# A change to a kernel

A Trainium2 kernel in raw Bass. Each change is traced through the code before it is run; then its result is given, and at the end why.

## The inputs

From the reference program:

~~~python
D_MODEL = 1024
BATCH = 1
SEQ = 512
DEPTH = 1
DEC_BATCH = 1
DEC_SEQ = 32
PAST_LEN = 128
CHUNK = 64
QBLOCK = 128
EPS = 1e-6
NEG_INF = -1e30
A_HEADS = 8
A_HEAD_DIM = 64
A_WIDTH = A_HEADS * A_HEAD_DIM
DECAY_LORA = 64
AAA_LORA = 64
GATE_LORA = 160
A_COLS = 3 * A_WIDTH + DECAY_LORA + AAA_LORA + GATE_LORA
GN_EPS = 64e-5
SPLIT_A = (A_WIDTH, 2 * A_WIDTH, 3 * A_WIDTH, 3 * A_WIDTH + DECAY_LORA,
           3 * A_WIDTH + DECAY_LORA + AAA_LORA)
B_HEADS = 4
B_HEAD_DIM = 64
B_VDIM = 2 * B_HEAD_DIM
B_QK_WIDTH = B_HEADS * 2 * B_HEAD_DIM
B_V_WIDTH = B_HEADS * B_VDIM
B_COLS = 2 * B_QK_WIDTH + B_V_WIDTH
GATE_COLS = 2 * D_MODEL
N_IN = A_COLS + B_COLS + GATE_COLS
SPLIT_IN = (A_COLS, A_COLS + B_QK_WIDTH, A_COLS + 2 * B_QK_WIDTH, A_COLS + B_COLS)
D_FF = ((8 * D_MODEL + 3 * 256 - 1) // (3 * 256)) * 256
kernel_name = 'rwkv7_diffattn_gated_streaming_encoder'
~~~

The reference program's inputs, by name, type and shape:

~~~text
x_prompt: float32 [1, 512, 1024]
x_sample: float32 [1, 32, 1024]
cache_k: float32 [1, 1, 128, 4, 2, 64]
cache_v: float32 [1, 1, 128, 4, 128]
state_wkv: float32 [1, 1, 8, 64, 64]
state_shift: float32 [1, 1, 1, 1824]
norm_mix_pre: float32 [1, 1024]
norm_mix_post: float32 [1, 1024]
norm_ffn_pre: float32 [1, 1024]
norm_ffn_post: float32 [1, 1024]
w_in: float32 [1, 1024, 5408]
b_gate: float32 [1, 2048]
rwkv_mu: float32 [1, 1824]
rwkv_w0: float32 [1, 512]
rwkv_w2: float32 [1, 64, 512]
rwkv_a0: float32 [1, 512]
rwkv_a2: float32 [1, 64, 512]
rwkv_g2: float32 [1, 160, 512]
rwkv_k_k: float32 [1, 512]
rwkv_k_a: float32 [1, 512]
rwkv_r_k: float32 [1, 8, 64]
rwkv_ln_w: float32 [1, 512]
rwkv_ln_b: float32 [1, 512]
diff_lq1: float32 [1, 64]
diff_lk1: float32 [1, 64]
diff_lq2: float32 [1, 64]
diff_lk2: float32 [1, 64]
diff_subln: float32 [1, 128]
w_out_a: float32 [1, 512, 1024]
w_out_b: float32 [1, 512, 1024]
w_o: float32 [1, 1024, 1024]
w_ffn_in: float32 [1, 1024, 5632]
w_ffn_out: float32 [1, 2816, 1024]
~~~

## The kernel

This version passes the check below. Parts that the changes do not touch are left out, as marked.

~~~python
import math
from contextlib import ExitStack
import numpy as np
import concourse.bass as bass
from concourse import mybir
ALU = mybir.AluOpType
ACT = mybir.ActivationFunctionType
AX = mybir.AxisListType
F32 = mybir.dt.float32
F32R = mybir.dt.float32r
P = 128
D = 1024
KT = D // P
SEQ, DEC, PAST = 512, 32, 128
TOK = SEQ + DEC
HALF = TOK // 2
J = TOK + 1
JS = SEQ + 1
CHUNK = 64
NCH = SEQ // CHUNK
EPS = 1e-6
NEG = -1e30
AH, AD = 8, 64
AW = AH * AD
CT = AW // P
GATE_LORA = 160
A_COLS = 3 * AW + 64 + 64 + GATE_LORA
GN_EPS = 64e-5
BH, BD_, BV = 4, 64, 128
BW = BH * BV
N_IN = A_COLS + 3 * BW + 2 * D
D_FF = ((8 * D + 3 * 256 - 1) // (3 * 256)) * 256
FT = D_FF // P
LAM_INIT = 0.8 - 0.6 * math.exp(0.0)
SCALE = BD_ ** -0.5
DECAY = math.exp(-0.5)
LEVELS = [2, 4, 8, 16, 32]
TILES = [(t * P, P) for t in range(SEQ // P)] + [(SEQ, DEC)]
NT = len(TILES)
SAMPLE = NT - 1
NC = 15
CCOL = [min(P * i, A_COLS - P) for i in range(NC)]
# ... lines 43 to 45 left out
PV_N = PV_BG + 2 * KT
K_ID, K_SC = 0, P
K_M0 = K_SC + 2 * P
K_LV = K_M0 + P
K_BD = K_LV + len(LEVELS) * 64
K_I64 = K_BD + P
K_SCAN = K_I64 + 64
K_N = K_SCAN + J
# ... lines 54 to 71 left out
DENSE = [("qkv", i) for i in range(12)] + [("c", i) for i in range(NC)]
DENSE += [(k, i) for k in ("gB", "gA", "outB", "outA", "wo") for i in range(8)]
FFN_BLOCK0 = len(DENSE)
DENSE += [(("ug", "uv")[i % 2], i // 2) for i in range(2 * FT)]
DENSE += [("down", i) for i in range(8)]
BLOCK = {d: n for n, d in enumerate(DENSE)}
DOWN_PARTS = [(0, 8), (8, 7), (15, 7)]
UNITS, SEGS = [], []
for _kind, _i in DENSE:
    if _kind in ("outA", "outB"):
        if _i % 2 == 0:
            UNITS.append((_kind, _i // 2, 0))
        SEGS.append((len(UNITS) - 1, _kind, _i))
    elif _kind == "down":
        for _p in range(3):
            UNITS.append((_kind, _i, _p))
            SEGS.append((len(UNITS) - 1, _kind, _i))
    else:
        UNITS.append((_kind, _i, 0))
        SEGS.append((len(UNITS) - 1, _kind, _i))
UNIT_END = {u: max(n for n, s in enumerate(SEGS) if s[0] == u) + 1 for u in range(len(UNITS))}
BLOCK_END = {d: max(n for n, s in enumerate(SEGS) if s[1:] == d) + 1 for d in DENSE}
UNIT_OF = {}
for _n, _s in enumerate(SEGS):
    UNIT_OF.setdefault(_s[1:], []).append((_s[0], _n))
FFN_UNIT0 = UNIT_OF[("ug", 0)][0][0]
FFN_SEG0 = UNIT_OF[("ug", 0)][0][1]
DOWN_UNIT0 = UNIT_OF[("down", 0)][0][0]
WKV = [(t, g) for t in range(NT) for g in range(2)]
def levels(t):
    return range(len(LEVELS) if t < SAMPLE else len(LEVELS) - 1)
def schedule():
    def dense(kind, i, part=0, parts=1):
        return ("dense", kind, i, part, parts)
    def skew(n, *stages):
        return [(st, i - k) for i in range(n + len(stages) - 1) for k, st in enumerate(stages) if 0 <= i - k < n]
    def first_pair(steps, blocks):
        halves = [("dense", *d, hf, BY_TOKENS) for hf in range(2) for d in blocks]
        return steps[:-2] + halves[:1] + steps[-2:-1] + halves[1:2] + steps[-1:] + halves[2:]
    s = first_pair(skew(NT, "normA", "normB"), [("qkv", 0), ("qkv", 1)]) + [("params",)]
    s += [dense("qkv", i) for i in range(2, 12)]
    s += [("cache",)] + [("kvtok", t) for t in range(NT)]
    pieces = [dense("c", i, p, 4) for i in range(NC) for p in range(4)]
    heads = [(t, h) for t in range(NT) for h in range(BH)]
    s += [("attS", *heads[0]), ("attC", *heads[0]), ("attS", *heads[1])]
    left = 0
    for i, th in enumerate(heads):
        s += pieces[:1] + [("attP", *th)] + pieces[1:2]
        if i + 2 < len(heads):
            s += [("attC", *heads[i + 1]), ("attS", *heads[i + 2])]
        elif i + 1 < len(heads):
            s += [("attC", *heads[i + 1])]
        s += pieces[2:3] + [("attO", *th)]
        pieces = pieces[3:]
        while left < NC and (left + 1) * 4 <= (i + 1) * 3 - 3:
            s += [("shift", left)]
            left += 1
    s += pieces + [("oscale",)] + [("shift", i) for i in range(left, NC)]
    gates = [dense(k, i) for k in ("gB", "gA") for i in range(8)]
    quarters = [dense("gB", 2, p, 4) for p in range(4)]
    s += gates[:1] + [("lora",)] + gates[1:2]
    for st in skew(NT, "oA", "ofin"):
        s += [st]
        if st[0] == "ofin":
            s += quarters[:1]
            quarters = quarters[1:]
    s += [("ksquare", c) for c in range(CT)] + gates[3:4] + [("shiftout",)]
    gates = gates[4:]
    s += [("knorm", 0), ("knorm", 1)] + gates[:1] + [("knorm", 2), ("knorm", 3)] + gates[1:3]
    s += [("krsqrt",), ("rwA", 0)] + gates[3:4] + [("rwA", 1), ("rwB", 0)] + gates[4:6] + [("rw2", 0)]
    gates = gates[6:]
    for c in range(1, CT):
        s += gates[:1] + ([("rwA", c + 1)] if c + 1 < CT else []) + [("rwB", c)] + gates[1:2] + [("rw2", c)]
        gates = gates[2:]
    fill = [dense("outB", i, p, 2) for i in range(8) for p in range(2)]
    def filler(n):
        out, fill[:n] = fill[:n], []
        return out
    for t in range(NT):
        s += [("init",)] if t == SAMPLE else []
        if t == 0:
# ... lines 153 to 160 left out
        for lv in levels(t):
            for st in ("wm", "wd", "wt"):
                s += [(st, lv, t, g) for g in range(2)]
            s += [("yfin", t - 1, lv)] if t and lv < 2 else []
            s += [("init0",)] if (t, lv) == (0, 1) else []
            s += filler(1) if t == SAMPLE else []
        for st in ("wu", "ef", "chain0", "q", "ya"):
            s += [("w", st, t, g) for g in range(2)]
        s += filler(1)
        for st in ("yb",) + (("chain1",) if t < SAMPLE else ()):
            s += [("w", st, t, g) for g in range(2)]
        if t >= SAMPLE - 1:
            s += [("final", t, g) for g in range(2)]
    for st in ("ymean", "yvar", "yfin"):
        s += [(st, SAMPLE, g) for g in range(2)]
        s += filler(1)
    s += [("ysplit", c) for c in range(CT)] + filler(len(fill))
    s += [dense("outA", i) for i in range(8)]
    for r, kind in enumerate(("wo", "down")):
        for i in range(8):
            s += [dense(kind, i)] + ([("ztok", r, i - 1)] if i else [])
        s += [("ztok", r, 7), ("zS", r)]
        s += first_pair(skew(NT, "zA0", "zB", "zC"), [("ug", 0), ("uv", 0)]) + [("ffn",)] if r == 0 else [("zA1", t) for t in range(NT)]
    return s
BY_TOKENS = -2
SCHEDULE = schedule()
def fills(step):
    k = step[0]
    if k == "params":
        return ["pv"]
    if k in ("normB", "zC"):
        return ["n0", "n1"]
    if k == "cache":
        return ["ck"]
    if k == "kvtok":
        return ["k", "v"]
    if k == "attS":
        return ["s0", "s1"]
    if k == "attP":
        return ["pt"]
    if k in ("ofin", "attO"):
        return ["o"]
    if k == "shiftout":
        return ["s"]
    if k == "knorm":
        return ["q0", "q1"]
    if k == "rwA":
        return ["w0", "w1", "a0", "a1"]
    if k == "rw2":
        return ["b0", "b1"]
    if k == "init":
        return ["s"]
    if k == "w":
        return {"tok": ["t0", "t1"], "sb": ["b0", "b1"], "sk": ["k0", "k1"], "ya": [], "gv": ["gv"], "x0": ["x"], "wu": ["wu"],
                "ef": ["e0", "e1"] if step[2] < SAMPLE else ["e0"], "chain0": ["c"], "chain1": ["c"],
                "q": ["q"], "yb": ["y"]}[step[1]]
    if k in ("wm", "wd", "wt"):
        return [k[1]]
    if k == "final":
        return ["f"]
    if k in ("ymean", "yvar"):
        return ["m"]
# ... lines 223 to 227 left out
FILL = {}
# ... lines 229 to 231 left out
def encoder_kernel(nc, i_, o_):
# ... lines 233 to 235 left out
    def sb(name, shape, dt=F32, at=ctx):
        return at.enter_context(nc.sbuf_tensor(name, shape, dt))
    def sem(name):
        return ctx.enter_context(nc.semaphore(name))
# ... lines 240 to 245 left out
    ident = sb("ident", [P, P])
    ssq = sb("ssq", [P, NT])
    rms = sb("rms", [P, NT])
    rstd = sb("rstd", [P, NT])
    zsq = sb("zsq", [P, NT, KT])
    cst = sb("cst", [P, K_N], at=phase2)
    pv_rows = sb("pv_rows", [PV_N, P], at=phase2)
# ... lines 253 to 259 left out
    C = sb("C", [P, NC, J + 1], at=phase2)
# ... lines 261 to 267 left out
    X = sb("X", [P, 2, 4, P], at=phase2)
    XT = sb("XT", [P, 2, 4, P], at=phase2)
# ... lines 270 to 273 left out
    o_lo = sb("o_lo", [P, BH, TOK], F32R, at=phase2)
    xs = sb("xs", [P, NT, D], at=region)
    xn = sb("xn", [P, 2, D], at=region)
    region.close()
    qkv = sb("qkv", [P, 12, TOK], at=region)
    vtok = sb("vtok", [P, NT, BW], at=region)
    otok = sb("otok", [P, NT, BW], at=region)
    kout = sb("kout", [P, 2, BW], at=region)
    ck_in = sb("ck_in", [P, BW], at=region)
# ... lines 283 to 290 left out
    arec = sb("arec", [P, 4], at=region)
    ossq = sb("ossq", [P, NT * BH], at=region)
    orms = sb("orms", [P, NT * BH], at=region)
    orst = sb("orst", [P, NT * BH], at=region)
    subln = sb("subln", [P, BV], at=region)
    probs = qkv[:, 8:12, :].rearrange("p a t -> p (a t)")[:, 0:4 * BW].rearrange("p (b n t) -> p b n t", b=2, n=2)
    region.close()
    AR = sb("AR", [P, CT, 2, J], at=region)
# ... lines 299 to 318 left out
    S = sb("S", [P, FT, 2, TOK], F32R)
    x1 = sb("x1", [P, NT, D])
    z = sb("z", [P, NT, D])
    zT = sb("zT", [P, TOK])
    gain2 = sb("gain2", [P, D])
# ... lines 324 to 327 left out
    dps = [ctx.enter_context(nc.psum_tensor(f"dense{i}", [P, 2, 512], F32)) for i in range(2)]
    side = [ctx.enter_context(nc.psum_tensor(f"side{i}", [P, 512], F32)) for i in range(4)]
# ... lines 330 to 336 left out
    vch, ach = sem("vector_chain"), sem("scalar_chain")
    stored = sem("stored")
    kout_stored = [sem(f"kout_stored{i}") for i in range(2)]
    names = """ident_loaded x_sq x_normed x_hi cst_loaded small_loaded att_loaded gain_loaded lam_prod lam_exp
        params_done smax sattn o_rms o_scaled o_hi_done last_done shifted lora_a kinv shift_set rw_w rw_kk ksq ksqrt
        rw_g rw_p rw_gm rw_e2 rw_bo rw_done zeroed init_loaded xt_init x_upd st_bd
        y_sq y_hi_done y_done mixed mix_hi mix_done gain_used x1_loaded gain2_loaded z_sq z_sum zrms zres xrms xnorm z_hi
        f_tanh f_hi f_lo"""
    s_ = {n: sem(n) for n in names.split()}
    x_sems = [sem(f"x_loaded{t}") for t in range(NT)]
    def bank(step, f):
        return side[FILL[(step, f)] % 4]
    def open_bank(pe, step, f):
        n = FILL[(step, f)]
        if n >= 4:
            pe.wait_ge(drained[n % 4], n // 4)
        return side[n % 4]
    def full_bank(eng, step, f):
        n = FILL[(step, f)]
        eng.wait_ge(filled, n + 1)
        return side[n % 4]
    def drain_sem(step, f):
        return drained[FILL[(step, f)] % 4]
    def landed(eng, step, f):
        n = FILL[(step, f)]
        eng.wait_ge(drained[n % 4], n // 4 + 1)
    def block_full(eng, d):
        eng.wait_ge(seg_done, BLOCK_END[d])
        return dps[BLOCK[d] % 2]
    def block_sem(d):
        return dense_read[BLOCK[d] % 2]
    def block_landed(eng, d):
        eng.wait_ge(dense_read[BLOCK[d] % 2], BLOCK[d] // 2 + 1)
    class Chain:
        def __init__(self, eng, s):
            self.eng, self.s, self.count = eng, s, {}
        def __call__(self, ins):
            self.mark(ins, self.s, "")
        def mark(self, ins, s, name):
            self.count[name] = self.count.get(name, 0) + 1
            ins.then_inc(s, 1)
            self.eng.wait_ge(s, self.count[name])
    def x_rows(t):
        return i_["x_prompt"][0, t * P:(t + 1) * P, :] if t < SAMPLE else i_["x_sample"][0, :, :]
    def y_rows(t):
        return o_["y_prompt"][0, t * P:(t + 1) * P, :] if t < SAMPLE else o_["y_sample"][0, :, :]
    w_in = i_["w_in"][0].rearrange("(k p) n -> p k n", p=P)
    w_oa = i_["w_out_a"][0].rearrange("(k p) n -> p k n", p=P)
# ... lines 385 to 387 left out
    w_fo = i_["w_ffn_out"][0].rearrange("(k p) n -> p k n", p=P)
    COL0 = {"qkv": A_COLS, "gB": A_COLS + 3 * BW + D, "gA": A_COLS + 3 * BW}
    block = ctx.enter_context(nc.Block())
    def st_count(t, ch, g):
        return 4 * t + 2 * ch + g + 1
    def key_tiles(t):
        return [(kt * P, P) for kt in range(t + 1)] if t < SAMPLE else [(0, PAST), (PAST, DEC)]
    def chunks(t):
        return [(c, CHUNK) for c in range(2)] if t < SAMPLE else [(0, DEC)]
    def first(t):
        return TILES[t][0] if t < SAMPLE else JS
    N_SMALL, N_ATT = 16, 7
    @block.sync
    def _(sp):
        def rows(ap2, r0, n):
            sp.dma_start(pv_rows[r0:r0 + n, :], ap2).then_inc(s_["small_loaded"], 16)
        def load_parameters():
            sp.dma_start(cst[:, :], i_["cst"][:, :]).then_inc(s_["cst_loaded"], 16)
            for ap1, r0 in ((i_["state_shift"][0, 0, 0], PV_SHIFT), (i_["rwkv_mu"][0], PV_MU)):
                rows(ap1[0:14 * P].rearrange("(r c) -> r c", c=P), r0, 14)
                rows(ap1[A_COLS - P:A_COLS].rearrange("(r c) -> r c", c=P), r0 + 14, 1)
            for name, r0, n in (("rwkv_w0", PV_W0, 4), ("rwkv_a0", PV_A0, 4), ("rwkv_k_k", PV_KK, 4), ("rwkv_k_a", PV_KA, 4),
                                ("rwkv_ln_w", PV_LNW, 4), ("rwkv_ln_b", PV_LNB, 4), ("b_gate", PV_BG, 16)):
                rows(i_[name][0].rearrange("(r c) -> r c", c=P), r0, n)
            rows(i_["rwkv_r_k"][0].rearrange("(r a) c -> r (a c)", a=2), PV_RK, 4)
            sp.dma_start(wa2[0:64, :], i_["rwkv_w2"][0]).then_inc(s_["small_loaded"], 16)
# ... lines 414 to 420 left out
            sp.dma_start(subln[:, :], i_["diff_subln"][0].partition_broadcast(P)).then_inc(s_["att_loaded"], 16)
        for t in range(NT):
            sp.dma_start(xs[0:TILES[t][1], t, :], x_rows(t)).then_inc(x_sems[t], 16)
            if t == 0:
                sp.dma_start(gain[:, :], i_["norm_mix_pre"][0].partition_broadcast(P)).then_inc(s_["gain_loaded"], 16)
        for u, (kind, n, part) in enumerate(UNITS):
# ... lines 427 to 429 left out
            if FFN_UNIT0 <= u < DOWN_UNIT0:
                if u == FFN_UNIT0:
                    with sp.Fori(0, FT) as f:
                        for k in range(2):
                            s2 = (FFN_UNIT0 + k) % 2
# ... lines 435 to 440 left out
            dst = w_raw[:, slot, :]
            if kind in ("qkv", "gA", "gB", "c"):
                c0 = CCOL[n] if kind == "c" else COL0[kind] + n * P
                sp.dma_start(dst.rearrange("p (k n) -> p k n", k=KT), w_in[:, :, c0:c0 + P]).then_inc(raw_loaded[slot], 16)
# ... lines 445 to 451 left out
            else:
                k0, kn = DOWN_PARTS[part]
                sp.dma_start(dst[:, 0:kn * P].rearrange("p (k n) -> p k n", k=kn),
                             w_fo[:, k0:k0 + kn, n * P:(n + 1) * P]).then_inc(raw_loaded[slot], 16)
    @block.gpsimd
    def _(pool):
        def split(slot):
            nc.gpsimd.tensor_scalar(w_hi[:, slot, :], w_raw[:, slot, :], 1.0, 0.0, ALU.mult, ALU.add).then_inc(hi_split, 1)
        def split_lo(slot):
            nc.gpsimd.tensor_tensor(w_lo[:, slot, :], w_raw[:, slot, :], w_hi[:, slot, :].bitcast(F32),
                                    ALU.subtract).then_inc(w_split, 1)
        def unit(u):
            pool.wait_ge(raw_loaded[u % 2], 16 * (u // 2 + 1))
            if u >= 2:
                pool.wait_ge(seg_done, UNIT_END[u - 2])
            split(u % 2)
            pool.wait_ge(hi_split, u + 1)
            split_lo(u % 2)
        for u in range(FFN_UNIT0 + 2):
            unit(u)
        with pool.Fori(1, FT) as f:
            for k in range(2):
                u0 = FFN_UNIT0 + k
# ... lines 475 to 482 left out
    def ffn_mm(pe, three, b, u):
        for n in range(KT):
            ins = three(dps[b % 2], w_hi[:, u % 2, n * P:(n + 1) * P], w_lo[:, u % 2, n * P:(n + 1) * P],
                        h2_hi[:, n, :], h2_lo[:, n, :], n == 0, n == KT - 1)
        ins.then_inc(seg_done, 1)
    def wkv_pe(pe, step, transposes, close):
        t, g = step[2], step[3]
        n, j0 = TILES[t][1], first(t)
        heads = [(c, p) for c in range(2) for p in range(2)]
        if step[0] in ("wm", "wd", "wt"):
            lv = step[1]
# ... lines 494 to 527 left out
        elif st in ("sb", "sk"):
# ... lines 529 to 556 left out
        elif st == "ef":
            landed(pe, ("w", "wu", t, g), "wu")
            landed(pe, ("w", "tok", t, g), "t0")
            for ch, ln in chunks(t):
                b = open_bank(pe, step, f"e{ch}")
                r0, r1 = 64 * ch, 64 * ch + ln
                for c, p in heads:
                    h = 2 * c + p
                    out = b[64 * p:64 * p + 64, c * P:(c + 1) * P]
                    pe.matmul(out[:, 0:64], wu[r0:r1, g, h, 0, :], tok[r0:r1, g, 0, h, :], start=True, stop=True)
                    pe.matmul(out[:, 64:P], tok[r0:r1, g, 0, h, :], wu[r0:r1, g, h, 1, :], start=True, stop=False)
                    ins = pe.matmul(out[:, 64:P], tok[r0:r1, g, 1, h, :], tok[r0:r1, g, 2, h, :], start=False, stop=True)
                close(ins, step, f"e{ch}")
        elif st in ("chain0", "chain1"):
# ... lines 571 to 582 left out
        elif st == "q":
            b = open_bank(pe, step, "q")
            for p in range(2):
                landed(pe, ("w", "sb", t, g), f"b{p}")
            for c, p in heads:
                h = 2 * c + p
                ins = pe.matmul(b[64 * p:64 * p + 64, c * n:(c + 1) * n], wu[0:n, g, h, 0, :], lt[0:n, g, h, P:P + n],
                                start=True, stop=True)
            close(ins, step, "q")
        elif st == "ya":
            b = open_bank(pe, ("w", "yb", t, g), "y")
            for c, p in heads:
                h = 2 * c + p
                out = b[64 * p:64 * p + 64, c * n:(c + 1) * n]
# ... lines 597 to 605 left out
                    pe.wait_ge(s_["st_bd"], st_count(t, 0, g))
                for c in range(2):
                    ins = pe.matmul(b[:, c * n + 64 * ch:c * n + 64 * ch + ln], mbd[:, g, ch, c, :],
                                    qT[:, g, c, 64 * ch:64 * ch + ln], start=False, stop=True, skip_group_check=True)
            close(ins, step, "y")
    @block.tensor
    def _(pe):
        count = [0]
        def close(ins, step, f):
            assert FILL[(step, f)] == count[0], (step, f)
            count[0] += 1
            ins.then_inc(filled, 1)
        def three(acc, whi, wlo, rhi, rlo, first, final, halves=(0, 1)):
            for n, (w, r) in enumerate(((whi, rhi), (whi, rlo), (wlo, rhi))):
                for hf in halves:
                    ins = pe.matmul(acc[:, hf, 0:HALF], w, r[:, hf * HALF:(hf + 1) * HALF],
                                    start=first and n == 0, stop=final and n == 2)
            return ins
        def dense(kind, i, part, parts_):
            d = (kind, i)
            b = BLOCK[d]
            if parts_ == BY_TOKENS:
                landed(pe, ("normB" if kind == "qkv" else "zC", (2, SAMPLE)[part]), "n1")
                pe.wait_ge(s_["x_sq" if kind == "qkv" else "xrms"], NT)
            if kind == "outB":
                landed(pe, ("ofin", SAMPLE), "o")
            if kind == "down":
                pe.wait_ge(s_["f_lo"], FT)
            if b >= 2 and part == 0:
                pe.wait_ge(dense_read[b % 2], b // 2)
            acc = dps[b % 2]
            parts = UNIT_OF[d]
            for p, (u, seg) in enumerate(parts):
                pe.wait_ge(w_split, u + 1)
                if kind in ("outA", "outB"):
                    hi, lo = (y_hi, y_lo) if kind == "outA" else (o_hi, o_lo)
                    ops = [(k * 256 + (i % 2) * P, hi[:, k, :], lo[:, k, :]) for k in range(CT)]
                elif kind == "wo":
                    ops = [(k * P, S[:, k, 0, :], S[:, k, 1, :]) for k in range(KT)]
                elif kind == "down":
                    k0, kn = DOWN_PARTS[p]
                    ops = [(k * P, S[:, k0 + k, 0, :], S[:, k0 + k, 1, :]) for k in range(kn)]
                else:
                    hi, lo = (h2_hi, h2_lo) if kind in ("ug", "uv") else (h_hi, h_lo)
                    ops = [(k * P, hi[:, k, :], lo[:, k, :]) for k in range(KT)]
                here = range(len(ops) * part // parts_, len(ops) * (part + 1) // parts_) if parts_ > 0 else range(len(ops))
                for n in here:
                    if kind == "outA" and i == 0:
                        pe.wait_ge(s_["y_done"], 2 * (n + 1))
                    if kind == "wo" and i == 0:
                        pe.wait_ge(s_["mix_done"], n + 1)
                    c, rh, rl = ops[n]
                    ins = three(acc, w_hi[:, u % 2, c:c + P], w_lo[:, u % 2, c:c + P], rh, rl,
                                p == 0 and n == 0, p == len(parts) - 1 and n == len(ops) - 1,
                                (0, 1) if parts_ > 0 else (part,))
                if part == abs(parts_) - 1:
                    ins.then_inc(seg_done, 1)
        def transposes(step, f, pieces):
            b = open_bank(pe, step, f)
            for c0, src in pieces:
                n, m = src.shape[0], src.shape[1]
                ins = pe.transpose(b[0:m, c0:c0 + n], src, ident[0:n, 0:n])
            close(ins, step, f)
        pe.wait_ge(s_["ident_loaded"], 16)
        for step in SCHEDULE:
            k = step[0]
            if k == "dense":
                dense(*step[1:])
            elif k == "params":
                pe.wait_ge(s_["cst_loaded"], 16)
                pe.wait_ge(s_["small_loaded"], 16 * N_SMALL)
                transposes(step, "pv", [(0, pv_rows[:, :])])
            elif k == "normB":
                t = step[1]
                n = TILES[t][1]
                pe.wait_ge(s_["x_normed"], t + 1)
                for i in range(2):
                    transposes(step, f"n{i}", [(kk * n, xn[0:n, t % 2, (4 * i + kk) * P:(4 * i + kk + 1) * P])
                                               for kk in range(4)])
            elif k == "cache":
                pe.wait_ge(s_["att_loaded"], 16 * N_ATT)
                transposes(step, "ck", [(h * P, ck_in[:, h * P:(h + 1) * P]) for h in range(BH)])
            elif k == "kvtok":
                t0, n = TILES[step[1]]
                block_landed(pe, ("qkv", 11))
                if step[1] == 0:
                    block_landed(pe, ("qkv", 10))
                for f, b0 in (("k", 4), ("v", 8)):
                    transposes(step, f, [(h * P, qkv[:, b0 + h, t0:t0 + n]) for h in range(BH)])
            elif k == "attS":
                _, t, h = step
                t0, n = TILES[t]
                keys = t0 + n if t < SAMPLE else PAST + DEC
                if t == SAMPLE and h == 0:
                    landed(pe, ("cache",), "ck")
                for m in range(2):
                    b = open_bank(pe, step, f"s{m}")
                    lo, hi = 64 * m, 64 * m + 64
                    q = qkv[lo:hi, h, t0:t0 + n]
                    if t < SAMPLE:
                        ins = pe.matmul(b[0:n, 0:keys], q, qkv[lo:hi, 4 + h, 0:keys], start=True, stop=True)
                    else:
                        pe.matmul(b[0:n, 0:PAST], q, ckT[lo:hi, h, :], start=True, stop=True)
                        ins = pe.matmul(b[0:n, PAST:keys], q, qkv[lo:hi, 4 + h, t0:t0 + n], start=True, stop=True)
                    close(ins, step, f"s{m}")
            elif k == "attP":
                _, t, h = step
                n = TILES[t][1]
                pb = (t * BH + h) % 2
                pe.wait_ge(s_["sattn"], t * BH + h + 1)
                transposes(step, "pt", [(i * n, probs[0:n, pb, 0, c0:c0 + kn]) for i, (c0, kn) in enumerate(key_tiles(t))])
            elif k == "attO":
                _, t, h = step
                n = TILES[t][1]
                pb = (t * BH + h) % 2
                b = open_bank(pe, step, "o")
                landed(pe, ("attP", t, h), "pt")
                if h == 0:
                    landed(pe, ("kvtok", t), "v")
                kts = key_tiles(t)
                for i, (c0, kn) in enumerate(kts):
                    if t < SAMPLE:
                        v = vtok[0:P, i, h * BV:(h + 1) * BV]
                    else:
                        v = cv[:, h * BV:(h + 1) * BV] if i == 0 else vtok[0:DEC, SAMPLE, h * BV:(h + 1) * BV]
                    ins = pe.matmul(b[0:n, 0:BV], pT[0:kn, pb, i * n:(i + 1) * n], v,
                                    start=i == 0, stop=i == len(kts) - 1)
                close(ins, step, "o")
            elif k == "ofin":
                t0, n = TILES[step[1]]
                pe.wait_ge(s_["o_scaled"], step[1] + 1)
                transposes(step, "o", [(h * n, otok[0:n, step[1], h * BV:(h + 1) * BV]) for h in range(BH)])
            elif k == "shiftout":
                pe.wait_ge(s_["last_done"], 1)
                transposes(step, "s", [(0, last[:, :, :].rearrange("p g c -> p (g c)"))])
            elif k == "knorm":
                c = step[1]
                pe.wait_ge(s_["ksq"], c + 1)
                for i, (a, b_) in enumerate(((0, HALF), (HALF, J))):
                    b = open_bank(pe, step, f"q{i}")
                    close(pe.matmul(b[:, 0:b_ - a], cst[:, K_BD:K_BD + P], AR[:, c, 0, a:b_], start=True, stop=True),
                          step, f"q{i}")
            elif k == "rwA":
                c = step[1]
                if c == 0:
# ... lines 751 to 792 left out
            elif k == "ztok":
                _, r, i = step
                block_landed(pe, ("wo" if r == 0 else "down", i))
                transposes(step, "z0", [(t * P, zT[:, t * P:(t + 1) * P]) for t in range(4)])
                transposes(step, "z1", [(0, zT[:, SEQ:TOK])])
# ... lines 798 to 803 left out
            elif k == "ffn":
                with pe.Fori(1, FT) as f:
                    for kk in range(2):
                        b = FFN_BLOCK0 + kk
# ... lines 808 to 811 left out
    def _(act):
        A = Chain(act, ach)
        n_stored = [0]
        f_act = nc.scalar.activation
        def store(dst, src):
            act.dma_start(dst, src).then_inc(stored, 16)
            n_stored[0] += 1
        def drain(ins, step, f):
            ins.then_inc(drain_sem(step, f), 1)
        def halves(hi, step, f, t0, n, name, k0):
            b = full_bank(act, step, f)
            f_act(hi[:, k0:k0 + 4, t0:t0 + n], b[:, 0:4 * n].rearrange("p (k n) -> p k n", k=4), ACT.Copy).then_inc(
                s_[name], 1)
        act.dma_start(ident[:, :], i_["cst"][:, K_ID:K_ID + P]).then_inc(s_["ident_loaded"], 16)
        for step in SCHEDULE:
            k = step[0]
            if k == "params":
                b = full_bank(act, step, "pv")
                A(f_act(pvh[:, :], b[:, 0:PV_N], ACT.Copy, scale=0.5))
                drain(f_act(pv[:, :], b[:, 0:PV_N], ACT.Copy), step, "pv")
            elif k == "normA":
                t = step[1]
                t0, n = TILES[t]
                act.wait_ge(x_sems[t], 16)
                A(f_act(dps[0][0:n, :, :], xs[0:n, t, :].rearrange("p (a b) -> p a b", a=2), ACT.Square,
                        accum_out=ssq[0:n, t:t + 1]))
                A.mark(f_act(rms[0:n, t:t + 1], ssq[0:n, t:t + 1], ACT.Sqrt, scale=1.0 / D, bias=EPS), s_["x_sq"], "x_sq")
            elif k == "normB":
                for i in range(2):
                    halves(h_hi, step, f"n{i}", *TILES[step[1]], "x_hi", 4 * i)
            elif k == "cache":
                act.wait_ge(s_["lam_prod"], 2)
                A.mark(f_act(lam2[:, 2:4], lam2[:, 0:2], ACT.Exp), s_["lam_exp"], "lam_exp")
                b = full_bank(act, step, "ck")
                drain(f_act(ckT[:, :, :], b[:, 0:BW].rearrange("p (h t) -> p h t", h=BH), ACT.Copy), step, "ck")
            elif k == "kvtok":
                t = step[1]
                t0, n = TILES[t]
                if t >= 2:
                    act.wait_ge(kout_stored[t % 2], 16 * (t // 2))
                b = full_bank(act, step, "k")
                drain(f_act(kout[0:n, t % 2, :], b[0:n, 0:BW], ACT.Copy), step, "k")
                landed(act, step, "k")
                kd, vd = (o_["k_prompt"], o_["v_prompt"]) if t < SAMPLE else (o_["k_sample"], o_["v_sample"])
                r0 = t0 if t < SAMPLE else 0
                act.dma_start(kd[0, 0, r0:r0 + n].rearrange("t h n d -> t (h n d)"), kout[0:n, t % 2, :]).then_inc(
                    kout_stored[t % 2], 16)
                landed(act, step, "v")
                store(vd[0, 0, r0:r0 + n].rearrange("t h e -> t (h e)"), vtok[0:n, t, :])
            elif k == "attS":
                _, t, h = step
                t0, n = TILES[t]
                idx = t * BH + h
                pb = idx % 2
                keys = t0 + n if t < SAMPLE else PAST + DEC
                for m in range(2):
                    b = full_bank(act, step, f"s{m}")
                    act.wait_ge(s_["smax"], 2 * idx + m + 1)
                    drain(f_act(probs[0:n, pb, m, 0:keys], b[0:n, 0:keys], ACT.Exp, bias=amax[0:n, 2 * pb + m:2 * pb + m + 1],
                                scale=SCALE, accum_out=asum[0:n, 2 * pb + m:2 * pb + m + 1]), step, f"s{m}")
            elif k == "attP":
                _, t, h = step
                n = TILES[t][1]
                pb = (t * BH + h) % 2
                b = full_bank(act, step, "pt")
                if t < SAMPLE:
                    drain(f_act(pT[:, pb, 0:(t + 1) * n], b[:, 0:(t + 1) * n], ACT.Copy), step, "pt")
                else:
                    f_act(pT[:, pb, 0:n], b[:, 0:n], ACT.Copy).then_inc(ach, 1)
                    A.count[""] = A.count.get("", 0) + 1
                    drain(f_act(pT[0:DEC, pb, n:2 * n], b[0:DEC, n:2 * n], ACT.Copy), step, "pt")
            elif k == "attO":
                _, t, h = step
                n, idx = TILES[t][1], t * BH + h
                b = full_bank(act, step, "o")
# ... lines 887 to 896 left out
            elif k == "shiftout":
# ... lines 898 to 900 left out
                for g, name in enumerate(("shift_prompt", "shift_sample")):
                    dst = o_[name][0, 0, 0]
                    store(dst[0:14 * P].rearrange("(r c) -> r c", c=P), lastT[g * NC:g * NC + 14, :])
                    store(dst[14 * P:A_COLS].rearrange("(r c) -> r c", c=A_COLS - 14 * P), lastT[g * NC + 14:g * NC + 15, G2P:P])
# ... lines 905 to 982 left out
            elif k == "final":
# ... lines 984 to 989 left out
                landed(act, step, "f")
                store(o_["wkv_prompt" if t < SAMPLE else "wkv_sample"][0, 0, 4 * g:4 * g + 4].rearrange(
                    "(c p) v k -> (p v) c k", p=2), sout[:, :, :])
            elif k == "ymean":
# ... lines 994 to 1020 left out
            elif k == "zS":
                r = step[1]
                for i, (n, a, b_) in enumerate(((P, 0, SAMPLE), (DEC, SAMPLE, NT))):
                    act.wait_ge(s_["z_sum"], 2 * r + i + 1)
                    A.mark(f_act(rms[0:n, a:b_], ssq[0:n, a:b_], ACT.Sqrt, scale=1.0 / D, bias=EPS), s_["zrms"], "zrms")
            elif k == "zA1":
                t = step[1]
                act.wait_ge(s_["zres"], NT + t + 1)
                store(y_rows(t), z[0:TILES[t][1], t, :])
            elif k == "zB":
# ... lines 1031 to 1041 left out
            elif k == "ffn":
                pa, pb_ = dps[FFN_BLOCK0 % 2], dps[(FFN_BLOCK0 + 1) % 2]
                def pair(j, before):
                    act.wait_ge(seg_done, j * 2 + (FFN_SEG0 + 1))
                    if before:
                        act.wait_ge(dense_read[FFN_BLOCK0 % 2], j + FFN_BLOCK0 // 2)
                    f_act(f_t.rearrange("p (a b) -> p a b", a=2), pa[:, :, 0:HALF], ACT.Tanh, scale=0.5).then_inc(
                        s_["f_tanh"], 1)
                    act.wait_ge(dense_read[(FFN_BLOCK0 + 1) % 2], j + ((FFN_BLOCK0 + 1) // 2 + 1))
                    dst = S[:, bass.ds(j, 1), 0, :] if before else S[:, 0:1, 0, :]
                    f_act(dst, f_s.unsqueeze(1), ACT.Copy, scale=0.5).then_inc(s_["f_hi"], 1)
                pair(0, False)
                with act.Fori(1, FT) as j:
                    pair(j, True)
            elif k == "dense":
                _, kind, i, part, parts = step
                d = (kind, i)
# ... lines 1059 to 1065 left out
                acc = block_full(act, d)
                if kind == "qkv":
                    f_act(qkv[:, i, :].rearrange("p (a b) -> p a b", a=2), acc[:, :, 0:HALF], ACT.Copy).then_inc(
                        block_sem(d), 1)
                elif kind == "c":
# ... lines 1071 to 1073 left out
                elif kind in ("gA", "gB"):
                    col = PV_BG + i + (KT if kind == "gB" else 0)
                    dst = (mb if kind == "gB" else ga)[:, i, :].rearrange("p (a b) -> p a b", a=2)
                    f_act(dst, acc[:, :, 0:HALF], ACT.Tanh, scale=0.5, bias=pvh[:, col:col + 1]).then_inc(block_sem(d), 1)
                elif kind in ("wo", "down"):
                    if d == ("wo", 0):
                        act.wait_ge(s_["mix_done"], 8)
                        act.dma_start(gain[:, :], i_["norm_mix_post"][0].partition_broadcast(P)).then_inc(
                            s_["gain_loaded"], 16)
                        act.dma_start(gain2[:, :], i_["norm_ffn_pre"][0].partition_broadcast(P)).then_inc(
                            s_["gain2_loaded"], 16)
                        for t in range(NT):
                            act.dma_start(x1[0:TILES[t][1], t, :], x_rows(t)).then_inc(s_["x1_loaded"], 16)
                    if i:
                        full_bank(act, ("ztok", int(kind == "down"), i - 1), "z1")
                    f_act(zT[:, :].rearrange("p (a b) -> p a b", a=2), acc[:, :, 0:HALF], ACT.Copy).then_inc(block_sem(d), 1)
        act.wait_ge(stored, 16 * n_stored[0])
# ... lines 1091 to 1093 left out
    def _(dve):
        V = Chain(dve, vch)
        vec = nc.vector
        def drain(ins, step, f):
            ins.then_inc(drain_sem(step, f), 1)
        def rw_slots(c):
            return [tmp[:, sl, :] for sl in (3 * (c % 2), 3 * (c % 2) + 1, 3 * (c % 2) + 2, 6, 7, 8)]
        def low(hi, lo, step, f, t0, n, name, count, k0):
            b = full_bank(dve, step, f)
            dve.wait_ge(s_[name], count)
            drain(vec.tensor_tensor(lo[:, k0:k0 + 4, t0:t0 + n], b[:, 0:4 * n].rearrange("p (k n) -> p k n", k=4),
                                    hi[:, k0:k0 + 4, t0:t0 + n].bitcast(F32), ALU.subtract), step, f)
        for step in SCHEDULE:
# ... lines 1107 to 1110 left out
                V.mark(vec.tensor_copy(C[:, :, JS:JS + 1], pv[:, PV_SHIFT:PV_SHIFT + NC].unsqueeze(2)),
                       s_["shift_set"], "shift_set")
            elif k == "normA":
                t = step[1]
                t0, n = TILES[t]
                dve.wait_ge(s_["x_sq"], t + 1)
                V(vec.reciprocal(rstd[0:n, t:t + 1], rms[0:n, t:t + 1]))
                if t == 0:
                    dve.wait_ge(s_["gain_loaded"], 16)
                if t >= 2:
                    full_bank(dve, ("normB", t - 2), "n1")
                V.mark(vec.scalar_tensor_tensor(out=xn[0:n, t % 2, :], in0=xs[0:n, t, :], scalar=rstd[0:n, t:t + 1],
                                                in1=gain[0:n, :], op0=ALU.mult, op1=ALU.mult), s_["x_normed"], "x_normed")
            elif k == "normB":
                t = step[1]
                for i in range(2):
                    low(h_hi, h_lo, step, f"n{i}", *TILES[t], "x_hi", 2 * t + i + 1, 4 * i)
            elif k == "cache":
                dve.wait_ge(s_["att_loaded"], 16 * N_ATT)
                V(vec.tensor_scalar(subln[:, :], subln[:, :], 1.0 - LAM_INIT, None, ALU.mult))
                for m in range(2):
                    V(vec.tensor_tensor(lamv[:, 4, :], lamv[:, 2 * m, :], lamv[:, 2 * m + 1, :], ALU.mult))
                    V.mark(vec.tensor_reduce(lam2[:, m:m + 1], lamv[:, 4, :], AX.X, ALU.add), s_["lam_prod"], "lam_prod")
                dve.wait_ge(s_["lam_exp"], 1)
                V(vec.tensor_tensor(nlam[:, :], lam2[:, 3:4], lam2[:, 2:3], ALU.subtract))
                V(vec.tensor_scalar(nlam[:, :], nlam[:, :], -LAM_INIT, None, ALU.add))
            elif k == "kvtok":
                n = TILES[step[1]][1]
                b = full_bank(dve, step, "v")
                drain(vec.tensor_copy(vtok[0:n, step[1], :], b[0:n, 0:BW]), step, "v")
            elif k == "attS":
                _, t, h = step
                t0, n = TILES[t]
                idx = t * BH + h
                pb = idx % 2
                keys = t0 + n if t < SAMPLE else PAST + DEC
                if idx >= 2:
                    landed(dve, ("attP", *divmod(idx - 2, BH)), "pt")
                for m in range(2):
                    b = full_bank(dve, step, f"s{m}")
                    if t < SAMPLE:
                        V(vec.memset(b[0:CHUNK, keys - CHUNK:keys], NEG))
                    c = 2 * pb + m
                    V(vec.reduce_max(amax[0:n, c:c + 1], b[0:n, 0:keys], AX.X))
                    V.mark(vec.tensor_scalar(amax[0:n, c:c + 1], amax[0:n, c:c + 1], -SCALE, None, ALU.mult),
                           s_["smax"], "smax")
            elif k == "attC":
                _, t, h = step
                t0, n = TILES[t]
                pb = (t * BH + h) % 2
                keys = t0 + n if t < SAMPLE else PAST + DEC
                landed(dve, ("attS", t, h), "s0")
                landed(dve, ("attS", t, h), "s1")
                a0, a1 = arec[0:n, 2 * pb:2 * pb + 1], arec[0:n, 2 * pb + 1:2 * pb + 2]
                V(vec.reciprocal(arec[0:n, 2 * pb:2 * pb + 2], asum[0:n, 2 * pb:2 * pb + 2]))
# ... lines 1166 to 1186 left out
            elif k == "shift":
                i = step[1]
                block_landed(dve, ("c", i))
                V(vec.tensor_copy(last[:, :, i], C[:, i, SEQ:J + 1:J - SEQ]))
                V(vec.tensor_tensor(dtmp[:, :], C[:, i, 0:J], C[:, i, 1:1 + J], ALU.subtract))
# ... lines 1192 to 1353 left out
            elif k == "zS":
                r = step[1]
                for i, (n, a, b_) in enumerate(((P, 0, SAMPLE), (DEC, SAMPLE, NT))):
                    V.mark(vec.tensor_reduce(ssq[0:n, a:b_], zsq[0:n, a:b_, :], AX.X, ALU.add), s_["z_sum"], "z_sum")
                dve.wait_ge(s_["zrms"], 2 * r + 2)
                V(vec.reciprocal(rstd[:, 0:SAMPLE], rms[:, 0:SAMPLE]))
                V(vec.reciprocal(rstd[0:DEC, SAMPLE:NT], rms[0:DEC, SAMPLE:NT]))
            elif k in ("zA0", "zA1"):
                r, t = int(k[-1]), step[1]
                n = TILES[t][1]
                if t == 0:
                    dve.wait_ge(s_["x1_loaded"], 16 * NT)
                    landed(dve, ("ztok", r, 7), "z0")
                    landed(dve, ("ztok", r, 7), "z1")
# ... lines 1368 to 1383 left out
            elif k == "ffn":
                sa, sb_ = FFN_BLOCK0 % 2, (FFN_BLOCK0 + 1) % 2
                a0, b0 = FFN_BLOCK0 // 2, (FFN_BLOCK0 + 1) // 2
                fs2 = f_s.rearrange("p (a b) -> p a b", a=2)
                ft2 = f_t.rearrange("p (a b) -> p a b", a=2)
                def pair(j, loop):
                    dve.wait_ge(s_["f_tanh"], j + 1)
                    if loop:
                        dve.wait_ge(s_["f_lo"], j)
                    vec.scalar_tensor_tensor(out=fs2, in0=ft2, scalar=1.0, in1=dps[sa][:, :, 0:HALF], op0=ALU.add,
                                             op1=ALU.mult).then_inc(dense_read[sa], 1)
                    dve.wait_ge(dense_read[sa], j + (a0 + 1))
                    dve.wait_ge(seg_done, j * 2 + (FFN_SEG0 + 2))
                    vec.tensor_tensor(fs2, fs2, dps[sb_][:, :, 0:HALF], ALU.mult).then_inc(dense_read[sb_], 1)
                    dve.wait_ge(dense_read[sb_], j + (b0 + 1))
                    dve.wait_ge(s_["f_hi"], j + 1)
                    hi = S[:, bass.ds(j, 1), 0, :] if loop else S[:, 0:1, 0, :]
                    lo = S[:, bass.ds(j, 1), 1, :] if loop else S[:, 0:1, 1, :]
                    vec.scalar_tensor_tensor(out=lo, in0=f_s.unsqueeze(1), scalar=0.5, in1=hi.bitcast(F32), op0=ALU.mult,
                                             op1=ALU.subtract).then_inc(s_["f_lo"], 1)
                pair(0, False)
                with dve.Fori(1, FT) as j:
                    pair(j, True)
            elif k == "dense":
                _, kind, i, part, parts = step
                d = (kind, i)
                if part < abs(parts) - 1 or kind in ("ug", "uv"):
                    continue
                if kind == "outB":
                    block_landed(dve, ("gB", i))
                    acc = block_full(dve, d)
                    m2 = mb[:, i, :].rearrange("p (a b) -> p a b", a=2)
                    vec.scalar_tensor_tensor(out=m2, in0=m2, scalar=1.0, in1=acc[:, :, 0:HALF], op0=ALU.add,
                                             op1=ALU.mult).then_inc(block_sem(d), 1)
                elif kind == "outA":
                    block_landed(dve, ("gA", i))
                    acc = block_full(dve, d)
                    ga2 = ga[:, i, :].rearrange("p (a b) -> p a b", a=2)
                    vec.scalar_tensor_tensor(out=ga2, in0=ga2, scalar=1.0, in1=acc[:, :, 0:HALF], op0=ALU.add,
                                             op1=ALU.mult).then_inc(block_sem(d), 1)
                    block_landed(dve, d)
                    block_landed(dve, ("outB", i))
                    V.mark(vec.tensor_tensor(mb[:, i, :], ga[:, i, :], mb[:, i, :], ALU.add), s_["mixed"], "mixed")
                    for m in [i - 1] * (i > 0) + [i] * (i == 7):
# ... lines 1428 to 1432 left out
_INS = ["x_prompt", "x_sample", "cache_k", "cache_v", "state_wkv", "state_shift", "norm_mix_pre", "norm_mix_post",
# ... lines 1434 to 1436 left out
_OUTS = [("y_prompt", (1, SEQ, D)), ("y_sample", (1, DEC, D)), ("k_prompt", (1, 1, SEQ, BH, 2, BD_)),
         ("v_prompt", (1, 1, SEQ, BH, BV)), ("wkv_prompt", (1, 1, AH, AD, AD)), ("shift_prompt", (1, 1, 1, A_COLS)),
         ("k_sample", (1, 1, DEC, BH, 2, BD_)), ("v_sample", (1, 1, DEC, BH, BV)), ("wkv_sample", (1, 1, AH, AD, AD)),
         ("shift_sample", (1, 1, 1, A_COLS))]
def kernel(**inputs):
# ... lines 1442 to 1445 left out
    for name in _INS:
        a = np.ascontiguousarray(inputs[name])
        arrays[f"in_{name}"] = a
        ins[name] = nc.dram_tensor(f"in_{name}", a.shape, F32, kind="ExternalInput").ap()
    arrays["in_cst"] = constants()
    ins["cst"] = nc.dram_tensor("in_cst", (P, K_N), F32, kind="ExternalInput").ap()
    for name, shape in _OUTS:
        outs[name] = nc.dram_tensor(f"out_{name}", shape, F32, kind="ExternalOutput").ap()
# ... lines 1454 to 1457 left out
~~~

## The check

Each version is built for the chip and then run in the instruction-level simulator with its race detector on. The run must end, and the outputs must be finite and agree with the reference within bounds. A version can fail by a data race, a semaphore race, a deadlock, NaN or inf, wrong values, a read of memory that it has not written, or a refusal by the build. The simulator fills memory that was never written with NaN and refuses most reads of bytes that still belong to an earlier tile.

## Change 1, to the kernel above

~~~diff
--- before.py
+++ after.py
@@ -109,10 +109,11 @@
         halves = [("dense", *d, hf, BY_TOKENS) for hf in range(2) for d in blocks]
         return steps[:-2] + halves[:1] + steps[-2:-1] + halves[1:2] + steps[-1:] + halves[2:]
     s = first_pair(skew(NT, "normA", "normB"), [("qkv", 0), ("qkv", 1)]) + [("params",)]
-    s += [dense("qkv", i) for i in range(2, 12)]
-    s += [("cache",)] + [("kvtok", t) for t in range(NT)]
+    s += [dense("qkv", i) for i in range(2, 9)]
+    s += [("ktok", 0), ("ktok", 1), dense("qkv", 9), ("ktok", 2), ("ktok", 3), dense("qkv", 10), ("ktok", 4), ("cache",)]
     pieces = [dense("c", i, p, 4) for i in range(NC) for p in range(4)]
     heads = [(t, h) for t in range(NT) for h in range(BH)]
+    s += [dense("qkv", 11)] + [("vtok", t) for t in range(NT)]
     s += [("attS", *heads[0]), ("attC", *heads[0]), ("attS", *heads[1])]
     left = 0
     for i, th in enumerate(heads):
@@ -192,8 +193,8 @@
         return ["n0", "n1"]
     if k == "cache":
         return ["ck"]
-    if k == "kvtok":
-        return ["k", "v"]
+    if k in ("ktok", "vtok"):
+        return [k[0]]
     if k == "attS":
         return ["s0", "s1"]
     if k == "attP":
@@ -629,8 +630,6 @@
                 pe.wait_ge(s_["x_sq" if kind == "qkv" else "xrms"], NT)
             if kind == "outB":
                 landed(pe, ("ofin", SAMPLE), "o")
-            if kind == "down":
-                pe.wait_ge(s_["f_lo"], FT)
             if b >= 2 and part == 0:
                 pe.wait_ge(dense_read[b % 2], b // 2)
             acc = dps[b % 2]
@@ -654,6 +653,8 @@
                         pe.wait_ge(s_["y_done"], 2 * (n + 1))
                     if kind == "wo" and i == 0:
                         pe.wait_ge(s_["mix_done"], n + 1)
+                    if kind == "down" and i == 0:
+                        pe.wait_ge(s_["f_lo"], DOWN_PARTS[p][0] + n + 1)
                     c, rh, rl = ops[n]
                     ins = three(acc, w_hi[:, u % 2, c:c + P], w_lo[:, u % 2, c:c + P], rh, rl,
                                 p == 0 and n == 0, p == len(parts) - 1 and n == len(ops) - 1,
@@ -685,17 +686,18 @@
             elif k == "cache":
                 pe.wait_ge(s_["att_loaded"], 16 * N_ATT)
                 transposes(step, "ck", [(h * P, ck_in[:, h * P:(h + 1) * P]) for h in range(BH)])
-            elif k == "kvtok":
+            elif k in ("ktok", "vtok"):
                 t0, n = TILES[step[1]]
-                block_landed(pe, ("qkv", 11))
-                if step[1] == 0:
-                    block_landed(pe, ("qkv", 10))
-                for f, b0 in (("k", 4), ("v", 8)):
-                    transposes(step, f, [(h * P, qkv[:, b0 + h, t0:t0 + n]) for h in range(BH)])
+                b0 = 4 if k == "ktok" else 8
+                block_landed(pe, ("qkv", b0 + 2))
+                block_landed(pe, ("qkv", b0 + 3))
+                transposes(step, k[0], [(h * P, qkv[:, b0 + h, t0:t0 + n]) for h in range(BH)])
             elif k == "attS":
                 _, t, h = step
                 t0, n = TILES[t]
                 keys = t0 + n if t < SAMPLE else PAST + DEC
+                if (t, h) == (0, 0):
+                    block_landed(pe, ("qkv", 7))
                 if t == SAMPLE and h == 0:
                     landed(pe, ("cache",), "ck")
                 for m in range(2):
@@ -721,7 +723,7 @@
                 b = open_bank(pe, step, "o")
                 landed(pe, ("attP", t, h), "pt")
                 if h == 0:
-                    landed(pe, ("kvtok", t), "v")
+                    landed(pe, ("vtok", t), "v")
                 kts = key_tiles(t)
                 for i, (c0, kn) in enumerate(kts):
                     if t < SAMPLE:
@@ -844,7 +846,7 @@
                 A.mark(f_act(lam2[:, 2:4], lam2[:, 0:2], ACT.Exp), s_["lam_exp"], "lam_exp")
                 b = full_bank(act, step, "ck")
                 drain(f_act(ckT[:, :, :], b[:, 0:BW].rearrange("p (h t) -> p h t", h=BH), ACT.Copy), step, "ck")
-            elif k == "kvtok":
+            elif k == "ktok":
                 t = step[1]
                 t0, n = TILES[t]
                 if t >= 2:
@@ -852,11 +854,14 @@
                 b = full_bank(act, step, "k")
                 drain(f_act(kout[0:n, t % 2, :], b[0:n, 0:BW], ACT.Copy), step, "k")
                 landed(act, step, "k")
-                kd, vd = (o_["k_prompt"], o_["v_prompt"]) if t < SAMPLE else (o_["k_sample"], o_["v_sample"])
-                r0 = t0 if t < SAMPLE else 0
+                kd, r0 = (o_["k_prompt"], t0) if t < SAMPLE else (o_["k_sample"], 0)
                 act.dma_start(kd[0, 0, r0:r0 + n].rearrange("t h n d -> t (h n d)"), kout[0:n, t % 2, :]).then_inc(
                     kout_stored[t % 2], 16)
+            elif k == "vtok":
+                t = step[1]
+                t0, n = TILES[t]
                 landed(act, step, "v")
+                vd, r0 = (o_["v_prompt"], t0) if t < SAMPLE else (o_["v_sample"], 0)
                 store(vd[0, 0, r0:r0 + n].rearrange("t h e -> t (h e)"), vtok[0:n, t, :])
             elif k == "attS":
                 _, t, h = step
@@ -1134,7 +1139,7 @@
                 dve.wait_ge(s_["lam_exp"], 1)
                 V(vec.tensor_tensor(nlam[:, :], lam2[:, 3:4], lam2[:, 2:3], ALU.subtract))
                 V(vec.tensor_scalar(nlam[:, :], nlam[:, :], -LAM_INIT, None, ALU.add))
-            elif k == "kvtok":
+            elif k == "vtok":
                 n = TILES[step[1]][1]
                 b = full_bank(dve, step, "v")
                 drain(vec.tensor_copy(vtok[0:n, step[1], :], b[0:n, 0:BW]), step, "v")
~~~

### Trace

1. Hunks in order.
   - Schedule: the five `kvtok` steps become `ktok` and `vtok`. K steps interleave with dense qkv 9 and 10, `cache` comes before qkv 11, and the V steps follow qkv 11.
   - `fills`: `[k[0]]` gives "k" or "v", which renumbers the `side` banks.
   - Tensor, `dense`: the wait `f_lo >= FT` at every down block is replaced by one wait per operand in down 0.
   - Tensor: transposes are split, with waits on qkv blocks b0+2 and b0+3. `attS` gains a wait on block 7, and `attO` names `vtok`.
   - Scalar: `kout` copy and store go under `ktok`, the V store under `vtok`.
   - Vector: the `vtok` copy goes under the new name.

2. Fill numbers, from the printed schedule. Five `normB` steps take fills 0..9 and `pv` takes 10. `ktok` 0..4 take 11..15, `cache` takes 16, `vtok` 0..4 take 17..21, and the first `attS` takes 22 and 23. The tensor engine walks the same list, so `assert FILL[(step, f)] == count[0]` holds for these, given a FILL built in schedule order (its lines are left out). `ktok` 0 opens bank 3 on `drained[3] >= 2`, the drain of fill 7. `cache` opens bank 0 on 4, the drain of fill 12. `vtok` 0 opens bank 1 on 4, the drain of fill 13. Each earlier user is drained by an engine that reaches that step without needing the new fill.

3. Can two increments meet one `drained` wait? `ktok` 0 on the scalar engine makes `drained[3]` 3, and fill 15 makes it 4. `vtok` 2 is fill 19, also bank 3, drained by the vector engine to 5. Fill 19 opens only after `drained[3] >= 4`, so the two engines' increments are ordered through the tensor engine. No ambiguity.

4. Do K transposes read finished bytes? `ktok` reads `qkv[:, 4 + h, ...]`, blocks 4..7. `block_landed(pe, ("qkv", 6))` is `dense_read[0] >= 4` and block 7 is `dense_read[1] >= 4`. Even blocks 0, 2, 4, 6 make four increments, and odd blocks 1, 3, 5, 7 make four. All come from the scalar copies, after each write. Blocks 8 and 9 may be copied to `qkv` meanwhile, but at other indices. For V, blocks 10 and 11 give 6 and 6, covering 8..11. The first and last `ktok` have the same waits, so the order inside the interleave does not matter.

5. `probs` is a view of qkv blocks 8..11. Can the exponentials overwrite V before its transposes? The scalar `attS` for head 0 waits `filled >= 23`, fill 22. The tensor engine closes fills 17..21 first, and the Trainium skill's tensor-engine page states that matmuls start and complete in program order. So all V transposes have read before `probs` is written. The extra `attS` wait on block 7 is already implied by the `vtok` waits of 6.

6. Does an earlier `kout` write land on live bytes? The region first holds `xs` (5*4096 = 20480 B) and `xn` (8192 B), up to 28672. Then `qkv` takes 12*544*4 = 26112, `vtok` ends at 36352, `otok` at 46592, and `kout` starts there. No overlap with `xs` or `xn`. `vtok` does overlap `xn`'s tail, but it is written later than all `normB` transposes, behind `full_bank`.

7. `kout` reuse: `ktok` 2 waits `kout_stored[0] >= 16`, `ktok` 3 waits `kout_stored[1] >= 16`, `ktok` 4 waits `kout_stored[0] >= 32`. One store per slot is in flight, and each store is issued after `landed(act, step, "k")`. The V store waits for fill "v" drained, and `vtok` holds separate rows per tile. The number of `store` calls is unchanged. `t0` and `n` are set again in the scalar `vtok` branch.

8. Can `cache` before qkv 11 lock up? The tensor engine waits `att_loaded` with units 0..10 done. Pool needs `seg_done` for unit u-2, so it can split units up to 12. The place in the unit loop where the attention loads are issued is left out, so how far the sync queue must be is not decided by the printed lines. An issue point that depends on qkv 11 being finished would lock. Nothing printed shows one.
   The vector `cache` step waits `lam_exp`, which the scalar engine raises after `ktok` 4 and qkv 10. Those need the tensor engine, the weights and scalar drains, and no later vector step. The scalar step waits `lam_prod`, which the vector engine gives before waiting `lam_exp`. No cycle there.

9. Down waits. FT = 22 and `DOWN_PARTS` starts at 0, 8, 15. The wait is `DOWN_PARTS[p][0] + n + 1`: part 0 n = 0 gives 1, part 1 n = 0 gives 9, part 2 n = 6 gives 22. Operand `k0 + k` for part 1 n = 0 is S index 8, whose `lo` write is the ninth `f_lo`. The same vector step waited `f_hi >= j + 1` before it, so the hi half is covered too. Blocks 1..7 have no wait, but the same tensor queue has already passed 22.

10. Does the later wait expose PSUM? FFN_BLOCK0 = 12 + 15 + 40 = 67, so down 0 is block 111 in `dps[1]`, with `dense_read[1] >= 55`. Odd blocks below 111 number 55, the last being 109, `ug` 21. Its vector read raises that count, and it waited `f_tanh`, so the scalar tanh read is also finished. The tensor engine may then write `dps[1]` while the vector engine multiplies from `dps[0]`. The tensors are `[P, 2, 512]` fp32, two banks each, so they share no bank, and the Trainium skill's PSUM page makes collisions a matter of bank and quadrant.
    Down 1 is block 112, wait 56. Even blocks below it number 56, ending at `uv` 21. That closes the other half.

11. Does early progress disturb `seg_done`? Only the tensor engine raises it, and the waits are lower bounds. A down segment raises it only after its `f_lo` waits. `zT` is written after block 111 is full, which already implies `f_lo` 22. The FFN loops on the vector and scalar engines do not wait for down blocks, so no cycle forms.

12. Names: `attO` waits `("vtok", t), "v"`, a fill that exists. No printed `kvtok` use remains, though left-out lines cannot be checked. The vector engine has no `ktok` work, and the scalar engine drains "k" only.

13. Weighing: no fault shows. The riskiest new access is down 0 reading S while the FFN's last pair is still running, closed by `pe.wait_ge(s_["f_lo"], DOWN_PARTS[p][0] + n + 1)`. The remaining doubt is the unseen issue point of the attention loads. The forecast is a pass.

Verdict before the run: it passes the check (chance of passing: 87 in 100).

### Result

The version passed the check.

## Why change 1 passed

A near version failed with a data race:

~~~text
RaceCondition: Single-core race (core 0)
READ(qkv) without proper synchronization with prior op WRITE(qkv) which is DVE instruction #39, but this READ is only synchronized with DVE instructions through #35.
Prior Instruction I-9263 : DVE TensorScalarPtr wait:S[vector_chain]>=18 out=[dt.float32@qkv_set+4352:[[6528, 128], [1, 128]]] in=[dt.float32@qkv_set+4864:[[6528, 128], [1, 128]], dt.float32@arec_set+1:[[4, 128], [1, 1]], dt.float32@qkv_set+4352:[[6528, 128], [1, 128]]] op0=AluOpType.mult reverse0=False op1=AluOpType.add reverse1=False apply_transpose=False is_tensor_scalar_addr=False is_scalar_tensor_tensor=True is_tensor_tensor_scan=False negate_second_output=False  update:S[sattn]++1
[cut]
~~~

From that version to this one:

~~~diff
--- before.py
+++ after.py
@@ -114,6 +114,6 @@
     pieces = [dense("c", i, p, 4) for i in range(NC) for p in range(4)]
     heads = [(t, h) for t in range(NT) for h in range(BH)]
-    s += [("attS", *heads[0]), dense("qkv", 11), ("attC", *heads[0]), ("attS", *heads[1])]
-    s += [("vtok", t) for t in range(NT)]
+    s += [dense("qkv", 11)] + [("vtok", t) for t in range(NT)]
+    s += [("attS", *heads[0]), ("attC", *heads[0]), ("attS", *heads[1])]
     left = 0
     for i, th in enumerate(heads):
~~~

The delicate place is `probs`, a view of `qkv[:, 8:12, :]`, the same bytes that hold V. It starts at element 8*544 = 4352. Every V transpose must therefore read before an attention step writes the bytes that it reads.

In the near version `("attS", *heads[0])` and `("attC", *heads[0])` stood before the `vtok` steps. The message names a DVE write at `qkv_set+4352`, 128 wide, with `update:S[sattn]++1`. It fits head 0's combine in `attC`, which takes `arec_set+1`. The unnamed READ is likely the tensor engine's `vtok` 0 transpose of `qkv[:, 8, 0:128]`, which covers those elements. `vtok` waits only on the qkv blocks' `dense_read` and on a bank, and neither orders it after that write. An order alone would not help: the scalar `Exp` would already have replaced V.

Here `s += [dense("qkv", 11)] + [("vtok", t) for t in range(NT)]` comes before `attS`. The V fills are 17 to 21 and head 0's are 22 and 23. The scalar engine writes `probs` only after `full_bank` sees `filled >= 23`, and the vector engine's `attC` follows `landed(dve, ("attS", t, h), "s0")`. The deciding rule, that a reused view is written only after its old readers finish, comes from the code; the Trainium skill's tensor-engine page adds that matmuls complete in program order.

The trace in hindsight. The forecast was right. Step 5 decided it: it asked whether the exponentials could overwrite V in the shared `probs` view and closed this with `filled >= 23`, the very order that the near version broke. Recounted, the fills (11 to 15, 16, 17 to 21, 22 and 23), the `f_lo` targets 1, 9 and 22, and blocks 111 and 112 with waits 55 and 56 all stand. 

Step 8 rested on left-out lines for where the attention loads are issued; the pass settles that doubt for the simulator, with no deadlock. Step 2 assumed that FILL is built in schedule order, and the build's assertion held. The finer down waits of steps 9 and 10 raised no race in this run. On a chip: not run.

To carry over. When steps of a schedule are reordered around a buffer that is a view of another, as `probs` is of `qkv` blocks 8 to 11, check that every read of the old contents finishes before the first write through the view, and name the wait that says so.
